# A change to a kernel

A Trainium2 kernel in raw Bass. Each change is traced through the code before it is run; then its result is given, and at the end why.

## The inputs

From the reference program:

~~~python
D_MODEL = 1024
BATCH = 1
SEQ = 256
DEPTH = 2
GRID_W = 64
CTX_LEN = 256
D_MIX = D_MODEL
F_GROUPS = 4
F_GROUP_DIM = 64
F_WIDTH = F_GROUPS * F_GROUP_DIM
MLA_HEADS = 8
QK_NOPE_DIM = 64
QK_ROPE_DIM = 32
V_HEAD_DIM = 64
MLA_WIDTH = MLA_HEADS * V_HEAD_DIM
Q_LORA_RANK = 256
KV_LORA_RANK = 128
CONV_WIDTH = D_MIX - F_WIDTH - MLA_WIDTH
CONV_KERNEL = 31
D_IN = F_WIDTH + Q_LORA_RANK + KV_LORA_RANK + QK_ROPE_DIM + 2 * CONV_WIDTH
SPLITS = (F_WIDTH,
          F_WIDTH + Q_LORA_RANK,
          F_WIDTH + Q_LORA_RANK + KV_LORA_RANK,
          F_WIDTH + Q_LORA_RANK + KV_LORA_RANK + QK_ROPE_DIM)
D_FF = 4 * D_MODEL
N_MOD = 6
ROPE_BASE = 10000.0
ROPE_AXIS_DIM = QK_ROPE_DIM // 2
ATTN_SCALE = (QK_NOPE_DIM + QK_ROPE_DIM) ** -0.5
Q_BLOCK = 128
EPS = 1e-6
DEPTH_2 = 1
N_BRANCH = 3
MIX_W = D_MODEL // 2
RWKV_HEAD = 64
RWKV_HEADS = MIX_W // RWKV_HEAD
RWKV_DECAY_RANK = 64
RWKV_A_RANK = 64
RWKV_G_RANK = 128
RWKV_GN_EPS = RWKV_HEAD * 1e-5
S5_GROUP = 16
def setup_inputs(seed=0):
    out = dict(first_inputs(seed))
    for name, value in second_inputs(seed + 1).items():
        if name != "x":
            out[name + "_2"] = value
    return out
def setup_inputs(seed=0):
    import zlib
    import numpy as np
    out = dict(_drawn_inputs(seed))
    spreads = {}
    factors = {'norm1_g': 3.886,
     'q_norm_g': 8.0,
     'kv_norm_g': 8.0,
     'b_dw': 8.0,
     'conv_ln_g': 4.95,
     'conv_ln_b': 8.0,
     'norm_mix_2': 3.165,
     'rw_w_up_2': 2.75,
     'rw_a0_2': 5.663,
     'rw_k_k_2': 64.0,
     'rw_k_a_2': 7.025,
     'rw_ln_w_2': 37.313,
     'rw_ln_b_2': 41.993,
     's5_a_re_2': 64.0,
     's5_a_im_2': 38.024,
     's5_b_re_2': 52.368,
     's5_b_im_2': 54.104,
     's5_c_re_2': 54.04,
     's5_c_im_2': 52.2,
     's5_log_step_2': 42.744,
     's5_b_glu_2': 64.0,
     'gla_norm_2': 7.646,
     'norm_mem_2': 8.0,
     'norm_xattn_2': 8.0,
     'norm_ffn_2': 17.091,
     'ffn_conv_b_2': 17.455,
     'norm_final_2': 7.968}
    for name, (base, spread) in spreads.items():
        noise = np.random.default_rng([zlib.crc32(name.encode()), seed]).standard_normal(out[name].shape)
        drawn = base * np.exp(spread * noise) if base else spread * noise
        out[name] = __import__('jax').numpy.asarray(drawn.astype(out[name].dtype))
    for name, factor in factors.items():
        out[name] = (out[name] * factor).astype(out[name].dtype)
    return out
~~~

## The kernel

This version passes the check below. Parts that the changes do not touch are left out, as marked.

~~~python
from contextlib import ExitStack
import numpy as np
import concourse.bass as bass
from concourse import mybir
F32 = mybir.dt.float32
ALU = mybir.AluOpType
ACT = mybir.ActivationFunctionType
AX = mybir.AxisListType.X
P = 128
T = 256
D = 1024
KD = D // P
LAYERS = 2
N_MOD = 6 * KD
HEADS, NOPE, ROPE, DV = 8, 64, 32, 64
# ... lines 16 to 25 left out
DFF = 4 * D
ATTN_SCALE = float(NOPE + ROPE) ** -0.5
MIX = 512
RH, RD = 8, 64
CHUNK = 64
NCH = T // CHUNK
# ... lines 32 to 38 left out
TILES_PER_CHUNK = 16
MOD_BLOCKS = N_MOD // 4
MOD_FIRST = 2 * KD // 4
# ... lines 42 to 46 left out
TAPS_EARLY = 46
# ... lines 48 to 57 stand in the diff
        for n in range(cols // P):
            for k in range(rows // P):
                out.append(((name, layer, n, k), array, layer, [(r0 + k * P, P, c0 + n * P, P)]))
    def z_tile(l, n, k):
# ... lines 62 to 69 left out
            return [(k * P, P, F_COLS + (n - 4) * P, P)]
# ... lines 71 to 76 stand in the diff
        for k in range(KD):
# ... lines 78 to 81 left out
    for l in range(LAYERS):
# ... lines 83 to 105 left out
        for n in range(WO_EARLY):
            for k in range(6):
                out.append((("wo", l, n, k), "w_o", l, [(k * P, P, n * P, P)]))
        gemm("pw2", "w_pw2", l, DC, DC)
# ... lines 110 to 117 stand in the diff
        out.append((("gkd", 0, 0, k), "w_in_2", 0, [(k * P, P, GLA0 + 1024, 16)]))
# ... lines 119 to 164 left out
for _n, _l, _c in VECTORS:
# ... lines 166 to 177 stand in the diff
    t["ones"] = np.ones((P, P))
# ... lines 179 to 184 left out
    norm = 1.0 / np.sqrt(T * 64)
    t["cn"] = (np.cos(ang) * norm).reshape(2, P, T).transpose(1, 0, 2).reshape(P, 2 * T)
    t["sn"] = (-np.sin(ang) * norm).reshape(2, P, T).transpose(1, 0, 2).reshape(P, 2 * T)
    pos = np.arange(T)
# ... lines 189 to 191 left out
    rope[64:96, :T] = 1.0
# ... lines 193 to 199 stand in the diff
    t["m_dt"] = (r < c) & (c // 16 == r // 16)
# ... lines 201 to 207 left out
    return np.concatenate([t[n] for n, _ in TABLES], 1).astype(np.float32)
def two_blocks(nc, weights, vectors, table_in, x_in, ctx_in, mem_in, c_in, s5b_in, s5c_in, out):
    stream = weight_stream()
    at = {key: i for i, (key, _, _, _) in enumerate(stream)}
    n_chunks = len(stream) // TILES_PER_CHUNK
    with ExitStack() as ctx:
        def sb(name, shape, dt=F32):
            return ctx.enter_context(nc.sbuf_tensor(name, shape, dt))
        def sem(name):
            return ctx.enter_context(nc.semaphore(name))
        xT = sb("xT", [P, KD, 2 * T])
        hT = sb("hT", [P, KD, 2 * T])
        ring = sb("ring", [P, SLOTS, TILES_PER_CHUNK, P])
        arena = sb("arena", [P, 16, 4 * T])
        aux = sb("aux", [P, 7, 4 * T])
        spare = sb("spare", [P, 4, 4 * T])
        tab = sb("tab", [P, NTAB])
        vec = sb("vec", [P, NCOL])
        modc = sb("modc", [P, LAYERS, N_MOD, 2])
        gain = sb("gain", [P, 2 * LAYERS, KD, 2])
# ... lines 228 to 234 left out
        def table(name):
            a, b = TAB[name]
            return tab[:, a:b]
# ... lines 238 to 242 left out
        flat = arena[:, :, :].rearrange("p a b -> p (a b)")
        hid = flat.rearrange("p (n t) -> p n t", n=DFF // P)
# ... lines 245 to 258 left out
        auxf = aux[:, :, :].rearrange("p a b -> p (a b)")
        sq = auxf[:, 0:4096].rearrange("p (n t) -> p n t", n=8)
# ... lines 261 to 263 left out
        fyT = auxf[:, 5632:6656].rearrange("p (n t) -> p n t", n=2)
# ... lines 265 to 273 stand in the diff
            return spare[:, i, :].rearrange("p (n t) -> p n t", t=T)
        xs = slice(T, 2 * T)
# ... lines 276 to 280 left out
        g_log, g_b = page(7)[:, 0:2, :], page(7)[:, 2:4, :]
# ... lines 282 to 287 left out
        s5b = spare[:, 0, :].rearrange("p (r n c) -> p r n c", r=2, n=S5T)
        s5bb = spare[:, 1, :].rearrange("p (r n c) -> p r n c", r=2, n=S5T)
        s5bt = spare[:, 2, :].rearrange("p (r g m) -> p r g m", r=2, g=4)
        s5c = spare[:, 3, :].rearrange("p (r n c) -> p r n c", r=2, n=S5T)
# ... lines 292 to 296 left out
        r_r, r_k, r_v, r_wg, r_lw, r_a, r_g, r_kk, r_b, r_e, r_at, r_kh, r_rt, r_a2, r_k2, r_bon = [page(i) for i in range(16)]
# ... lines 298 to 321 left out
        landed = [sem(f"slot{s}_landed") for s in range(SLOTS)]
        chunks_used = sem("chunks_used")
        names = ("small_loaded", "x_loaded", "stored", "act_order", "dve_order", "pool_order")
        names += ("silu_c", "squares", "h_ready", "ctx_scaled", "h_ctx_ready", "lora_squares", "cq_ready", "ckv_ready", "kr_turned", "kr_spread",
                  "q_nope", "max_ready", "prob_ready", "sum_ready", "conv_scaled", "conv_done", "conv_centred", "conv_act", "hidden",
# ... lines 327 to 333 stand in the diff
            b, n = plan[key]
            eng.wait_ge(bank_full[b], n)
        def taken(eng, key):
            b, n = plan[key]
            eng.wait_ge(bank_free[b], n)
        def bank(key):
            return ps[:, plan[key][0], :]
        def signaller(eng, order):
            count = {}
            def did(ins, name=None, key=None, wait=True):
                s = bank_free[plan[key][0]] if key is not None else S[name or order]
                at_key = ("bank", plan[key][0]) if key is not None else (name or order)
                ins.then_inc(s, 1)
                if wait:
                    if key is not None:
                        eng.wait_ge(s, plan[key][1])
                    else:
                        count[at_key] = count.get(at_key, 0) + 1
                        eng.wait_ge(s, count[at_key])
                elif key is None:
                    count[at_key] = count.get(at_key, 0) + 1
                return ins
            return did
        def side(l):
            return slice(0, 2 * T) if l == 0 else slice(T, 2 * T)
        def sides(l):
            return (0, 1) if l == 0 else (1,)
# ... lines 361 to 370 left out
        kept_turns = nc.dram_tensor("kept_turns", (P, 4, 2, 4 * T), F32).ap()
# ... lines 372 to 374 left out
        def _(pe):
# ... lines 376 to 379 left out
            def open_bank(key, pool="run"):
                b = pools[pool][turn[pool] % len(pools[pool])]
                turn[pool] += 1
                if uses[b]:
                    pe.wait_ge(bank_free[b], uses[b])
                uses[b] += 1
                plan[key] = (b, uses[b])
                return ps[:, b, :]
            def weight(key, wide=1):
                i = at[key]
                c, j = divmod(i, TILES_PER_CHUNK)
                while state["chunk"] < c:
                    if state["chunk"] >= 0:
                        state["owed"] += 1
                    state["chunk"] += 1
                    n = state["chunk"]
                    pe.wait_ge(landed[n % SLOTS], 16 * (n // SLOTS + 1))
                assert state["chunk"] == c
                if wide > 1:
                    assert j + wide <= TILES_PER_CHUNK
                    return ring[:, c % SLOTS, j:j + wide, :].rearrange("p a b -> p (a b)")
                return ring[:, c % SLOTS, j, :]
            def mm(o_, lhsT, rhs, start=True, stop=True, done=None):
                ins = nc.tensor.matmul(o_, lhsT, rhs, start=start, stop=stop, skip_group_check=True)
                if done is not None:
                    ins.then_inc(bank_full[plan[done][0]], 1)
                elif state["owed"]:
                    ins.then_inc(chunks_used, state["owed"])
                    state["owed"] = 0
            def gemm(name, l, n, K, rhs, o_, key, m=P, ready=None):
                for k in range(K):
                    if ready is not None:
                        ready(k)
                    w = weight((name, l, n, k))
                    mm(o_, w[:, 0:m], rhs(k), k == 0, k == K - 1, key if k == K - 1 else None)
# ... lines 415 to 439 left out
            def norm_stat_step(key, norm, k, s, K=KD):
                if k == 0:
                    open_bank(key, "hold")
                pe.wait_ge(S["squares"], KD * norm + k + 1)
                mm(bank(key)[:, s], ones, sq[:, k, s], k == 0, k == K - 1, key if k == K - 1 else None)
# ... lines 445 to 452 left out
            for l in range(LAYERS):
                s = side(l)
                for i, n in enumerate(Z_ORDER):
                    key = ("z", l, n)
                    sz = slice(0, 2 * T) if n in (2, 3) else s
# ... lines 458 to 464 stand in the diff
                    if l == 0:
# ... lines 466 to 574 left out
                for n in range(2):
                    key = ("pw2", l, n)
                    o_ = open_bank(key)
                    gemm("pw2", l, n, 2, lambda k: cact[:, k, s], o_[:, s], key,
                         ready=lambda k: pe.wait_ge(S["conv_act"], 2 * l + k + 1))
                for n in range(2):
                    taken(pe, ("pw2", l, n))
                for n in range(KD + 2):
                    if n < KD:
# ... lines 584 to 586 left out
                        for k in range(6 if early else 0, KD):
# ... lines 588 to 616 stand in the diff
            def hs(k):
# ... lines 618 to 778 left out
            def product(name, lhs, rhs, needs=()):
                for half in range(2):
                    for nd in needs:
                        taken(pe, (nd, half))
                    blocks((name, half), lhs, rhs, (2 * half, 2 * half + 1))
# ... lines 784 to 924 left out
        def _(act):
# ... lines 926 to 929 left out
            def squares(k, s, src_ready=None):
                if src_ready is not None:
                    taken(act, src_ready)
                did(f(sq[:, k, s], xT[:, k, s], ACT.Square), "squares", wait=False)
# ... lines 934 to 941 left out
            def table_of(func):
                did(f(warm[:, 0:1], eps6, func))
            root(("st", 0), rinv, slice(0, 2 * T), 1.0 / D)
            def mod_rows_out(l, q):
                key = ("modp", l, q)
                finished(act, key)
                did(f(mod_rows[:, q % 2, :], bank(key), ACT.Copy), key=key, wait=False)
            for q in range(MOD_FIRST):
                mod_rows_out(0, q)
            def modulated(norm, l, g, which, s_list):
                for k in range(KD):
                    act.wait_ge(S["scaled"], KD * norm + k + 1)
                    if k == 0:
                        act.wait_ge(S["gains"], norm + 1)
                    for sd in s_list:
# ... lines 957 to 962 stand in the diff
                    root(("st", 2), rinv, slice(0, 2 * T), 1.0 / D)
                if l == 0:
                    modulated(0, 0, 0, 0, (0, 1))
                else:
                    modulated(2, 1, 2, 0, (1,))
                    for k in range(KD):
                        act.wait_ge(S["ctx_scaled"], k + 1)
                        did(f(hT[:, k, 0:T], hT[:, k, 0:T], ACT.Identity, bias=modc[:, 1, k, 0:1], scale=gain[:, 2, k, 0:1]),
                            "h_ctx_ready", wait=False)
# ... lines 972 to 1039 left out
                for k in range(2):
                    act.wait_ge(S["conv_scaled"], 2 * l + k + 1)
                    did(f(cact[:, k, s], conv[:, k, s], ACT.Silu, bias=col("conv_ln_b", l, k),
                          scale=col("conv_ln_g", l, k)), "conv_act")
# ... lines 1044 to 1046 left out
                table_of(ACT.Sqrt)
# ... lines 1048 to 1081 stand in the diff
            def flat2(pg, half):
                return pg[:, 2 * half:2 * half + 2, :].rearrange("p a t -> p (a t)")
            def copied(key, dst, func=ACT.Copy, n=T, m=P, wait=False, **kw):
                finished(act, key)
                did(f(dst, bank(key)[0:m, 0:n], func, **kw), key=key, wait=wait)
# ... lines 1087 to 1168 left out
            def product(name, dst):
                for half in range(2):
                    copied((name, half), flat2(dst, half), n=512)
# ... lines 1172 to 1240 left out
        def _(pool):
            did = signaller(pool, "pool_order")
            for l in range(LAYERS):
# ... lines 1244 to 1247 left out
                for t in range(len(todo)):
                    nk = key_tiles(todo[t][2]) * P
# ... lines 1250 to 1263 stand in the diff
                        S[f"s5_back{g % 2}"], 16)
            for i in range(2):
                pool.wait_ge(S[f"s5_spilled{i}"], 32)
# ... lines 1267 to 1296 left out
        def _(dve):
# ... lines 1298 to 1310 left out
            def scaled(norm, s, key, name="scaled"):
                taken(dve, key)
                did(v.reciprocal(rinv[:, s], rinv[:, s]))
                for k in range(KD):
                    did(v.tensor_tensor(hT[:, k, s], xT[:, k, s], rinv[:, s], ALU.mult), name, wait=False)
# ... lines 1316 to 1322 stand in the diff
                did(ts(q[2], q[2], 1.0 / (2 * np.pi), None, ALU.mult))
# ... lines 1324 to 1342 left out
                did(tt(q[12], q[9], ar, ALU.mult))
# ... lines 1344 to 1379 stand in the diff
            for l in range(LAYERS):
# ... lines 1381 to 1460 left out
                taken(dve, ("cvar", l))
# ... lines 1462 to 1469 stand in the diff
                            ss = slice(sd * T, (sd + 1) * T)
                            ins = v.scalar_tensor_tensor(xT[:, n, ss], bank(key)[:, ss],
                                                         modc[:, l, gate + n, sd:sd + 1], xT[:, n, ss], ALU.mult, ALU.add)
                            did(ins, key=key if sd == 1 else None, wait=False)
                residual("wo", 2 * KD)
# ... lines 1475 to 1483 stand in the diff
                return pg[:, 2 * half:2 * half + 2, :].rearrange("p a t -> p (a t)")
# ... lines 1485 to 1491 left out
            for k in range(KD):
                did(stt(hT[:, k, xs], xT[:, k, xs], both[:, k:k + 1], rinv2[:, 0:T], ALU.mult, ALU.mult), "h2_ready", wait=False)
# ... lines 1494 to 1517 left out
            did(stt(g_tmp[:, :, :], g_log[:, :, :], -1.0, g_log[:, :, :], ALU.mult, ALU.max), "gla_dve")
# ... lines 1519 to 1526 stand in the diff
# ... lines 1527 to 1610 left out
            for n in range(4):
                did(stt(r_bon[:, n, :], r_r[:, n, :], col("rw_r_k_2", 0, n), r_k[:, n, :], ALU.mult, ALU.mult),
# ... lines 1613 to 1620 stand in the diff
                recip(flat2(r_e, half))
# ... lines 1622 to 1752 left out
            for k in range(KD):
                did(stt(xT[:, k, xs], xT[:, k, xs], col("norm_final_2", 0, k), rinv[:, xs], ALU.mult, ALU.mult), "result",
                    wait=False)
        @block.sync
# ... lines 1757 to 1763 stand in the diff
            for c in range(n_first):
                sp.dma_start(ring[:, c, :, :], weights[c, :, :, :]).then_inc(landed[c], 16)
            with sp.Fori(1, n_chunks // SLOTS) as i:
                for c in range(SLOTS):
                    sp.wait_ge(chunks_used, i * SLOTS + (c - SLOTS + 1))
                    sp.dma_start(ring[:, c, :, :], weights[i * SLOTS + c, :, :, :]).then_inc(landed[c], 16)
            sp.wait_ge(S["result"], KD)
            sp.dma_start(out, xT[:, :, T:2 * T]).then_inc(S["stored"], 16)
            sp.wait_ge(S["stored"], 16)
# ... lines 1773 to 1776 left out
    for key, array, layer, pieces in weight_stream():
# ... lines 1778 to 1784 left out
        parts, width = [], 0
# ... lines 1786 to 1823 left out
    for name, order in (("s5_b_re_2", (0, 1, 2)), ("s5_b_im_2", (0, 1, 2)), ("s5_c_re_2", (0, 2, 1)), ("s5_c_im_2", (0, 2, 1))):
# ... lines 1825 to 1833 left out
    out = nc.dram_tensor("result", (P, KD, T), F32, kind="ExternalOutput").ap()
# ... lines 1835 to 1839 left out
~~~

## The check

Each version is built for the chip and then run in the instruction-level simulator with its race detector on. The run must end, and the outputs must be finite and agree with the reference within bounds. A version can fail by a data race, a semaphore race, a deadlock, NaN or inf, wrong values, a read of memory that it has not written, or a refusal by the build. The simulator fills memory that was never written with NaN and refuses most reads of bytes that still belong to an earlier tile. The race detector takes semaphore waits and drains, with what follows from them, as order. Queue order serves between TensorE's matmuls and transposes, except in the row-tile case below; on another engine it does not order a compute instruction's write after an earlier compute instruction's read, whatever the distance. It also counts as data races, when nothing orders them, two engines on one PSUM bank and 32-partition quadrant, reads included; two matmuls from different row tiles of one tiling mode into one bank and quadrant; and two Pool instructions in which different Q7 cores both read or both write the same 16 partitions, the cores being counted from each operand's start partition. A wait on an engine's compute instruction covers its earlier compute instructions. Most reads of SBUF or PSUM bytes last written under another tensor's name are refused, padding included.

## Change 1, to the kernel above

~~~diff
--- before.py
+++ after.py
@@ -48,10 +48,24 @@
 BRANCH_ORDER = [(n, b) for n in range(3) for b in (1, 2)] + [(n, 0) for n in range(3)]
 BRANCH_ORDER += [(n, b) for n in range(3, D // 128) for b in (1, 2, 0)]
 LAG = 3
-SLOTS = 5
+SLOTS = 4
 ROUND = 12582912.0
 TWO_PI = 6.2831850
 DECAY = float(np.exp(-0.5))
+PAIRS1 = DFF // P // 2
+PAIRS2 = KD // 2
+PRODUCTS = (("a11", "b11"), ("a12", "b21"), ("s4", "b22"), ("s1", "t1"), ("s3", "t3"), ("s2", "t2"), ("a22", "t4"))
+PLACE = {"p1": 0, "p2": 1, "p3": 2, "p5": 3, "p7": 4, "p6": 5, "p4": 6}
+ROLES = {"a11": 0, "a12": 1, "s1": 2, "a22": 3}
+SUMS = {"s2": 0, "s3": 1, "s4": 2}
+def mlp_order(l):
+    halves = 2 if l == 0 else 1
+    per = PAIRS1 // halves
+    out = []
+    for hf in range(halves):
+        out += [("m1", hf, p, 0, 1) for p in range(hf * per, hf * per + per)]
+        out += [("m2", hf, p, g, per // 4) for p in range(PAIRS2) for g in range(per // 4)]
+    return out
 def weight_stream():
     out = []
     def gemm(name, array, layer, rows, cols, n_tiles=None, r0=0, c0=0):
@@ -71,6 +85,9 @@
         return [(k * P, P, A_COLS + (n - 6) * P, P)]
     def aligned():
         while len(out) % 4:
+            out.append((("pad", len(out)), None, 0, []))
+    def whole():
+        while len(out) % TILES_PER_CHUNK:
             out.append((("pad", len(out)), None, 0, []))
     def mod(l, q):
         aligned()
@@ -110,8 +127,16 @@
         for n in range(KD):
             for k in range(6 if n < WO_EARLY else 0, KD):
                 out.append((("wo", l, n, k), "w_o", l, [(k * P, P, n * P, P)]))
-        gemm("mlp1", "w_mlp1", l, D, DFF)
-        gemm("mlp2", "w_mlp2", l, DFF, D)
+        whole()
+        for what, hf, p, g, n in mlp_order(l):
+            for role in range(4):
+                for j in range(4):
+                    c = 2 * p + role // 2
+                    if what == "m1":
+                        r, array = j + 4 * (role % 2), "w_mlp1"
+                    else:
+                        r, array = 2 * (4 * (n * hf + g) + j) + role % 2, "w_mlp2"
+                    out.append(((what, l, hf, p, g, role, j), array, l, [(r * P, P, c * P, P)]))
     gemm("glain", "w_in_2", 0, D, 1024, c0=GLA0)
     gemm("glago", "w_in_2", 0, D, MIX, c0=GLA0 + 1024 + 16)
     for k in range(KD):
@@ -166,12 +191,13 @@
     COL[_n, _l or 0] = NCOL
     NCOL += _c
 TABLES = [("ident", P), ("ones", P), ("headones", P), ("dft", 2 * P), ("cn", 2 * T), ("sn", 2 * T), ("rope", 2 * T),
-          ("scan", 4 * T), ("eye", 64), ("m_d", 64), ("m_dt", 64), ("m_o", 64), ("m_lt", 64), ("m_le", 64),
-          ("pos", T), ("pick", 2), ("quarter", 1), ("eps6", 1), ("eps12", 1), ("epsgn", 1), ("eps5", 1)]
+          ("scan", T), ("eye", 64), ("m_d", 64), ("m_dt", 64), ("m_o", 64), ("m_lt", 64), ("m_le", 64),
+          ("pick", 2), ("quarter", 1), ("eps6", 1), ("eps12", 1), ("epsgn", 1), ("eps5", 1), ("pos", T)]
 TAB, NTAB = {}, 0
 for _n, _c in TABLES:
     TAB[_n] = (NTAB, NTAB + _c)
     NTAB += _c
+NTAB -= T
 def tables():
     t = {}
     t["ident"] = np.eye(P)
@@ -193,7 +219,7 @@
     rope[64:96, T:] = np.concatenate([np.cos(ang), np.cos(ang)], 0)
     rope[96:128, T:] = np.concatenate([-np.sin(ang), np.sin(ang)], 0)
     t["rope"] = rope
-    t["scan"] = np.broadcast_to((np.arange(4 * T) % CHUNK != 0).astype(float), (P, 4 * T))
+    t["scan"] = np.broadcast_to((np.arange(T) % CHUNK != 0).astype(float), (P, T))
     r, c = (np.arange(P) % 64)[:, None], np.arange(64)[None, :]
     t["eye"] = (r == c)
     t["m_d"] = (c < r) & (c // 16 == r // 16)
@@ -265,9 +291,45 @@
         mod_rows = fyT
         roped = auxf[:, 6656:7168]
         small2 = sb("small2", [P, 20, 16])
+        sums = sb("sums", [P, 2, 3, 512])
         pend = sb("pend", [P, 4, NCH])
         gend = sb("gend", [P, 2, NCH])
         raw = sb("raw", [P, 2, T + 1])
+        rawf = raw[:, :, :].rearrange("p a t -> p (a t)")
+        quads = [(l,) + step for l in range(LAYERS) for step in mlp_order(l)]
+        quad_chunk = [at[(what, l, hf, p, g, 0, 0)] // TILES_PER_CHUNK for l, what, hf, p, g, _ in quads]
+        quad_first = {(l, hf, what, p, g): n for n, (l, what, hf, p, g, _) in enumerate(quads)}
+        def width(l):
+            return T if l == 0 else T // 2
+        def half_a(l):
+            return slice(0, T) if l == 0 else slice(T, T + P)
+        def half_b(l):
+            return slice(T, 2 * T) if l == 0 else slice(T + P, 2 * T)
+        def h_form(l, f):
+            if l == 0:
+                return spare[:, f, :].rearrange("p (j t) -> p j t", t=T)
+            return hT[:, 2 * f:2 * f + 2, 0:T].rearrange("p a (b t) -> p a b t", t=P)
+        def h_form_tile(l, f, j):
+            if l == 0:
+                return spare[:, f, j * T:(j + 1) * T]
+            return hT[:, 2 * f + j // 2, (j % 2) * P:(j % 2) * P + P]
+        def h_quarter(l, i, tokens):
+            a = hT[:, 4 * i:4 * i + 4, tokens]
+            return a if l == 0 else a.rearrange("p (a b) t -> p a b t", b=2)
+        def hid_tile(l, n):
+            w = 2 * width(l)
+            return flat[:, n * w:(n + 1) * w]
+        def hid_form(l, f, kp):
+            w = width(l)
+            o_ = 8 * T * 2 * 2 + (4 * kp + f) * w
+            return flat[:, o_:o_ + w]
+        def scratch(l, i):
+            w = width(l)
+            if l == 0:
+                return auxf[:, 4096 + i * w:4096 + (i + 1) * w]
+            if i < 4:
+                return rawf[:, i * w:(i + 1) * w]
+            return auxf[:, 6144 + (i - 4) * w:6144 + (i - 3) * w]
         def page(i):
             return arena[:, i, :].rearrange("p (n t) -> p n t", t=T)
         def spage(i):
@@ -327,7 +389,7 @@
                   "x1_square", "x1_root", "h2_ready", "s5_loaded", "mem_loaded", "mem_squares", "mem_ready", "mem_kept", "mem_back", "scaled",
                   "gla_dve", "gla_act", "gla_done", "s5_act", "s5_dve", "s5_turn", "s5_tabs", "s5_scanned", "s5_states", "s5_states_v", "s5_spilled0", "s5_spilled1", "s5_back0", "s5_back1",
                   "s5_gelu", "y_s5_ready", "rw_shifted", "rw_squash", "rw_dve", "rw_act", "y_rw_ready", "merged",
-                  "xmax", "xprob", "fconv", "fsilu", "fgate", "gains", "conv_first", "result")
+                  "pos_loaded", "h_half", "h_forms", "quad_sums", "first_product", "hid_forms", "x_next", "xmax", "xprob", "fconv", "fsilu", "fgate", "gains", "conv_first", "result")
         S = {n: sem(n) for n in names}
         plan = {}
         def finished(eng, key):
@@ -458,7 +520,7 @@
                     o_ = open_bank(key)
                     def ready(k, i=i, n=n, l=l):
                         if i == 0:
-                            pe.wait_ge(S["h_ready"], KD * 2 * l + k + 1)
+                            pe.wait_ge(S["h_ready"], KD * l + k + 1)
                         if n == 2 and l == 1:
                             pe.wait_ge(S["h_ctx_ready"], k + 1)
                     gemm("z", l, n, KD, lambda k: hT[:, k, sz], o_[:, sz], key, ready=ready)
@@ -588,29 +650,64 @@
                             mm(o_[:, s], weight(("wo", l, n, k)), hT[:, k, s], k == 0, k == KD - 1, key if k == KD - 1 else None)
                     if n >= 2:
                         norm_stat_step(("st", 2 * l + 1), 2 * l + 1, n - 2, s)
-                for n in range(DFF // P):
-                    key = ("m1", l, n)
-                    o_ = open_bank(key)
-                    def ready(k, n=n, l=l):
+                per = PAIRS1 // (2 if l == 0 else 1)
+                last_half = 1 if l == 0 else 0
+                def h_act(form, j, first, l=l):
+                    if form == "b11":
+                        if first:
+                            pe.wait_ge(S["h_half"], (16 if l else 0) + j + 1)
+                        return hT[:, j, half_a(l)]
+                    if form in ("b21", "b22"):
+                        if first:
+                            pe.wait_ge(S["h_half"], (16 if l else 0) + (8 if form == "b22" and l == 0 else 4) + j + 1)
+                        return hT[:, 4 + j, half_a(l) if form == "b21" else half_b(l)]
+                    f = ("t1", "t3", "t2", "t4").index(form)
+                    if first and j == 0:
+                        pe.wait_ge(S["h_forms"], 4 * l + f + 1)
+                    return h_form_tile(l, f, j)
+                def hid_act(form, kp, hf, first, l=l):
+                    w = width(l)
+                    done = PAIRS1 * l + per * hf + kp + 1
+                    if form in ("b11", "b21", "b22"):
+                        if first and form == "b11":
+                            pe.wait_ge(S["hidden"], done)
+                        o_ = hid_tile(l, 2 * kp + (form != "b11"))
+                        return o_[:, w:2 * w] if form == "b22" else o_[:, 0:w]
+                    if first and form == "t1":
+                        pe.wait_ge(S["hid_forms"], done)
+                    return hid_form(l, ("t1", "t3", "t2", "t4").index(form), kp)
+                def stat_of_x(n, l=l):
+                    if l == 0:
+                        norm_stat_step(("st", 2), 2, n, slice(0, 2 * T))
+                    else:
                         if n == 0:
-                            pe.wait_ge(S["h_ready"], KD * (2 * l + 1) + k + 1)
-                    gemm("mlp1", l, n, KD, lambda k: hT[:, k, s], o_[:, s], key, ready=ready)
-                for n in range(KD + 2):
-                    if n < KD:
-                        key = ("m2", l, n)
-                        o_ = open_bank(key)
-                        def ready(k, n=n, l=l):
-                            if n == 0:
-                                pe.wait_ge(S["hidden"], DFF // P * l + k + 1)
-                        gemm("mlp2", l, n, DFF // P, lambda k: hid[:, k, s], o_[:, s], key, ready=ready)
-                    if n >= 2 and l == 0:
-                        norm_stat_step(("st", 2), 2, n - 2, slice(0, 2 * T))
-                    if n >= 2 and l == 1:
-                        k = n - 2
-                        if k == 0:
                             open_bank(("st", 4), "hold")
-                        pe.wait_ge(S["squares"], KD * 4 + 2 * k + 2)
-                        mm(bank(("st", 4)), ones, sq[:, k, :], k == 0, k == KD - 1, ("st", 4) if k == KD - 1 else None)
+                        pe.wait_ge(S["squares"], KD * 4 + 2 * n + 2)
+                        mm(bank(("st", 4)), ones, sq[:, n, :], n == 0, n == KD - 1, ("st", 4) if n == KD - 1 else None)
+                for what, hf, p, g, groups in mlp_order(l):
+                    n_quad = quad_first[l, hf, what, p, g]
+                    w = width(l)
+                    for i, (wf, af) in enumerate(PRODUCTS):
+                        b, o = divmod(i * w, 512)
+                        key = (what, l, hf, p, b)
+                        if g == 0 and o == 0:
+                            open_bank(key)
+                        closes = g == groups - 1 and (o + w == 512 or i == 6)
+                        for j in range(4):
+                            rhs = h_act(af, j, hf == 0 and p == 0) if what == "m1" else hid_act(af, 4 * g + j, hf, p == 0)
+                            if wf in ROLES:
+                                lhsT = weight((what, l, hf, p, g, ROLES[wf], j))
+                            else:
+                                lhsT = sums[:, n_quad % 2, SUMS[wf], j * P:(j + 1) * P]
+                            if i == 2 and j == 0:
+                                pe.wait_ge(S["quad_sums"], n_quad + 1)
+                            mm(bank(key)[:, o:o + w], lhsT, rhs, g == 0 and o == 0 and j == 0, g == groups - 1 and j == 3,
+                               key if closes and j == 3 else None)
+                    if what == "m2" and hf == last_half and g == 0 and p:
+                        stat_of_x(2 * p - 2)
+                        stat_of_x(2 * p - 1)
+                stat_of_x(KD - 2)
+                stat_of_x(KD - 1)
             pools["run"].append(7)
             gate_list = iter([("gateA", n, n) for n in range(14)] + [("gateB", n, 14 + n) for n in range(4)]
                              + [("gateC", n, 18 + n) for n in range(6)])
@@ -957,6 +1054,20 @@
                         o_ = hT[:, k, sd * T:(sd + 1) * T]
                         did(f(o_, o_, ACT.Identity, bias=modc[:, l, which + k, sd:sd + 1], scale=gain[:, g, k, sd:sd + 1]),
                             "h_ready" if sd == 1 else None, wait=False)
+            def modulated_halves(l):
+                norm = 2 * l + 1
+                act.wait_ge(S["gains"], norm + 1)
+                order = [(k, 0) for k in range(KD)] + [(k, 1) for k in (4, 5, 6, 7, 0, 1, 2, 3)] if l == 0 else [(k, 1) for k in range(KD)]
+                for k, sd in order:
+                    act.wait_ge(S["scaled"], KD * norm + k + 1)
+                    o_ = hT[:, k, sd * T:(sd + 1) * T]
+                    did(f(o_, o_, ACT.Identity, bias=modc[:, l, 3 * KD + k, sd:sd + 1], scale=gain[:, norm, k, sd:sd + 1]),
+                        "h_half", wait=False)
+            def first_product(l, what, hf, p):
+                key = (what, l, hf, p, 0)
+                finished(act, key)
+                w = width(l)
+                did(f(scratch(l, 3), bank(key)[:, 0:w], ACT.Copy), "first_product", wait=False)
             for l in range(LAYERS):
                 s = side(l)
                 if l == 1:
@@ -1048,34 +1159,53 @@
                 for n in range(KD):
                     squares(n, s, ("wo", l, n))
                 root(("st", 2 * l + 1), rinv, s, 1.0 / D)
-                modulated(2 * l + 1, l, 2 * l + 1, 3 * KD, sides(l))
-                if l == LAYERS - 1:
+                modulated_halves(l)
+                if l == 0:
                     did(f(small2[:, 0, :], cols("s5_log_step_2", 0, S5T), ACT.Exp), "s5_act")
                     act.wait_ge(S["s5_dve"], 1)
                     did(f(small2[:, 1, :], small2[:, 13, :], ACT.Exp))
                     act.wait_ge(S["s5_dve"], 2)
                     did(f(small2[:, 5, :], small2[:, 4, :], ACT.Sin, scale=TWO_PI))
                     did(f(small2[:, 7, :], small2[:, 6, :], ACT.Sin, scale=TWO_PI, bias=table("quarter")), "s5_act")
-                for n in range(DFF // P):
-                    finished(act, ("m1", l, n))
-                    did(f(hid[:, n, s], bank(("m1", l, n))[:, s], ACT.Relu), key=("m1", l, n), wait=False)
-                    if l == LAYERS - 1 and n % 6 == 5 and n // 6 < 4:
-                        g = n // 6
-                        act.wait_ge(S["s5_turn"], g + 1)
-                        if g >= 2:
-                            act.wait_ge(S[f"s5_spilled{g % 2}"], 16)
-                        did(f(aux[:, 3 + 2 * (g % 2), :], aux[:, 0, :], ACT.Sin, scale=TWO_PI))
-                        did(f(aux[:, 2 + 2 * (g % 2), :], aux[:, 1, :], ACT.Sin, scale=TWO_PI, bias=table("quarter")), "s5_tabs")
-                        act.dma_start(kept_turns[:, g, :, :], aux[:, 2 + 2 * (g % 2):4 + 2 * (g % 2), :]).then_inc(
-                            S[f"s5_spilled{g % 2}"], 16)
-                if l == LAYERS - 1:
-                    for i in range(2):
-                        act.wait_ge(S[f"s5_spilled{i}"], 32)
-                table_of(ACT.Sqrt)
-                for n in range(KD):
-                    squares(n, slice(0, 2 * T) if l == 0 else s, ("m2", l, n))
+                last_bank = 3 if l == 0 else 1
+                def relu_squared(hf, p, l=l):
+                    q = p - hf * (PAIRS1 // 2)
+                    two = flat[:, q * 4 * width(l):(q + 1) * 4 * width(l)]
+                    did(f(two, two, ACT.Relu))
+                    did(f(two, two, ACT.Square), "hidden", wait=False)
+                def squares_of_x(n, l=l):
+                    act.wait_ge(S["x_next"], 2 * KD * l + (KD if l == 0 else 0) + n + 1)
+                    squares(n, slice(0, 2 * T) if l == 0 else side(l))
                     if l == 1:
                         did(f(sq[:, n, 0:T], xT[:, n, xs], ACT.Square, scale=col("final_norm_g", 0, n)), "squares", wait=False)
+                before = None
+                for what, hf, p, g, groups in mlp_order(l):
+                    if g < groups - 1:
+                        continue
+                    if before is not None:
+                        taken(act, (before[0], l, before[1], before[2], last_bank))
+                    if before is not None and before[0] == "m1":
+                        relu_squared(*before[1:])
+                    if l == 0 and what == "m2" and hf == 1 and p == 0:
+                        for i in range(2):
+                            act.wait_ge(S[f"s5_spilled{i}"], 32)
+                        table_of(ACT.Sqrt)
+                    if l == 1 and what == "m2" and p == 0:
+                        table_of(ACT.Sqrt)
+                    if before is not None and before[0] == "m2" and hf == (1 if l == 0 else 0) and what == "m2":
+                        squares_of_x(2 * p - 2)
+                        squares_of_x(2 * p - 1)
+                    if l == 0 and what == "m2" and hf == 0:
+                        act.wait_ge(S["s5_turn"], p + 1)
+                        if p:
+                            act.wait_ge(S[f"s5_spilled{(p - 1) % 2}"], 16 * ((p - 1) // 2 + 1))
+                        did(f(aux[:, 3, :], aux[:, 0, :], ACT.Sin, scale=TWO_PI))
+                        did(f(aux[:, 2, :], aux[:, 1, :], ACT.Sin, scale=TWO_PI, bias=table("quarter")), "s5_tabs")
+                        act.dma_start(kept_turns[:, p, :, :], aux[:, 2:4, :]).then_inc(S[f"s5_spilled{p % 2}"], 16)
+                    first_product(l, what, hf, p)
+                    before = (what, hf, p)
+                squares_of_x(KD - 2)
+                squares_of_x(KD - 1)
             def rooted(key, dst, scale, eps, n=2 * T):
                 finished(act, key)
                 did(f(dst, bank(key)[:, 0:n], ACT.Sqrt, bias=table(eps), scale=scale), key=key)
@@ -1250,14 +1380,25 @@
                     pool.wait_ge(S["sum_ready"], len(steps(0)) * l + t + 1)
                     did(nc.gpsimd.tensor_scalar(prob[:, t % 4, 0:nk], prob[:, t % 4, 0:nk], small[:, 3, t:t + 1], None,
                                                 ALU.mult), "prob_ready", wait=False)
+                if l == 0:
+                    finished(pool, ("pv", 0, HEADS // 2 - 1))
+                    pool.dma_start(auxf[:, 6656:6656 + T], table_in[:, NTAB:NTAB + T]).then_inc(S["pos_loaded"], 16)
                 if l == LAYERS - 1:
                     finished(pool, ("pv", 1, HEADS // 2 - 1))
                     pool.dma_start(spare[:, 0, :], s5b_in).then_inc(S["s5_loaded"], 16)
                     pool.dma_start(spare[:, 3, :], s5c_in).then_inc(S["s5_loaded"], 16)
-                for n in range(DFF // P):
-                    taken(pool, ("m1", l, n))
-                    did(nc.gpsimd.tensor_tensor(hid[:, n, s], hid[:, n, s], hid[:, n, s], ALU.mult), "hidden", wait=False)
-            finished(pool, ("m2", 1, KD - 1))
+                per = PAIRS1 // (2 if l == 0 else 1)
+                for p in range(PAIRS1):
+                    w, kp = width(l), p % per
+                    pool.wait_ge(S["hidden"], PAIRS1 * l + p + 1)
+                    b11, b12 = hid_tile(l, 2 * kp)[:, 0:w], hid_tile(l, 2 * kp)[:, w:2 * w]
+                    b21, b22 = hid_tile(l, 2 * kp + 1)[:, 0:w], hid_tile(l, 2 * kp + 1)[:, w:2 * w]
+                    t1, t3, t2, t4 = (hid_form(l, f, kp) for f in range(4))
+                    did(nc.gpsimd.tensor_tensor(t1, b12, b11, ALU.subtract))
+                    did(nc.gpsimd.tensor_tensor(t3, b22, b12, ALU.subtract), wait=False)
+                    did(nc.gpsimd.tensor_tensor(t2, b22, t1, ALU.subtract))
+                    did(nc.gpsimd.tensor_tensor(t4, b21, t2, ALU.subtract), "hid_forms", wait=False)
+            finished(pool, ("m2", 1, 0, PAIRS2 - 1, 1))
             def turns_back(g):
                 for i in range(2):
                     pool.dma_start(s5_cs[g % 2][i], kept_turns[:, g, i, :].rearrange("p (n t) -> p n t", t=T)).then_inc(
@@ -1316,7 +1457,7 @@
             q = [small2[:, i, :] for i in range(20)]
             ar, ai = cols("s5_a_re_2", 0, S5T), cols("s5_a_im_2", 0, S5T)
             tt, ts, stt = v.tensor_tensor, v.tensor_scalar, v.scalar_tensor_tensor
-            def s5_parameters():
+            def s5_numbers():
                 dve.wait_ge(S["s5_act"], 1)
                 did(tt(q[2], q[0], ai, ALU.mult))
                 did(tt(q[13], q[0], ar, ALU.mult), "s5_dve")
@@ -1344,36 +1485,41 @@
                 did(tt(q[14], q[8], ai, ALU.mult))
                 did(tt(q[12], q[12], q[14], ALU.subtract))
                 did(tt(q[12], q[12], q[10], ALU.mult))
-                def turns(g):
-                    if g:
-                        dve.wait_ge(S["s5_tabs"], g)
-                    pos = table("pos").unsqueeze(1).to_broadcast([P, 4, T])
-                    hi = q[15][:, 4 * g:4 * g + 4].unsqueeze(2).to_broadcast([P, 4, T])
-                    lo = q[16][:, 4 * g:4 * g + 4].unsqueeze(2).to_broadcast([P, 4, T])
-                    a, r = (aux[:, i, :].rearrange("p (n t) -> p n t", t=T) for i in range(2))
-                    did(tt(a, pos, hi, ALU.mult))
-                    did(ts(r, a, ROUND, -ROUND, ALU.add, ALU.add))
-                    did(tt(a, a, r, ALU.subtract))
-                    did(tt(r, pos, lo, ALU.mult))
-                    did(tt(a, a, r, ALU.add))
-                    did(ts(r, a, ROUND, -ROUND, ALU.add, ALU.add))
-                    did(tt(a, a, r, ALU.subtract))
-                    did(stt(r, a, -1.0, a, ALU.mult, ALU.min), "s5_turn")
-                for g in range(4):
-                    turns(g)
-                dve.wait_ge(S["s5_loaded"], 32)
-                w_re, w_im = aux[:, 6, 0:512], aux[:, 6, 512:1024]
+            def turns(g):
+                if g:
+                    dve.wait_ge(S["s5_tabs"], g)
+                else:
+                    dve.wait_ge(S["pos_loaded"], 16)
+                pos = auxf[:, 6656:6656 + T].unsqueeze(1).to_broadcast([P, 4, T])
+                hi = q[15][:, 4 * g:4 * g + 4].unsqueeze(2).to_broadcast([P, 4, T])
+                lo = q[16][:, 4 * g:4 * g + 4].unsqueeze(2).to_broadcast([P, 4, T])
+                a, r = (aux[:, i, :].rearrange("p (n t) -> p n t", t=T) for i in range(2))
+                did(tt(a, pos, hi, ALU.mult))
+                did(ts(r, a, ROUND, -ROUND, ALU.add, ALU.add))
+                did(tt(a, a, r, ALU.subtract))
+                did(tt(r, pos, lo, ALU.mult))
+                did(tt(a, a, r, ALU.add))
+                did(ts(r, a, ROUND, -ROUND, ALU.add, ALU.add))
+                did(tt(a, a, r, ALU.subtract))
+                did(stt(r, a, -1.0, a, ALU.mult, ALU.min), "s5_turn")
+            def s5_inputs(part):
+                w_re, w_im = aux[:, 5, 0:512], aux[:, 5, 512:1024]
                 w_re = w_re.rearrange("p (n c) -> p n c", n=S5T)
                 w_im = w_im.rearrange("p (n c) -> p n c", n=S5T)
                 f_re = q[11].unsqueeze(2).to_broadcast([P, S5T, 32])
                 f_im = q[12].unsqueeze(2).to_broadcast([P, S5T, 32])
-                did(tt(w_re, s5b[:, 0, :, :], f_re, ALU.mult))
-                did(tt(w_im, s5b[:, 1, :, :], f_im, ALU.mult))
-                did(tt(s5bb[:, 0, :, :], w_re, w_im, ALU.subtract))
-                did(tt(w_re, s5b[:, 1, :, :], f_re, ALU.mult))
-                did(tt(w_im, s5b[:, 0, :, :], f_im, ALU.mult))
-                did(tt(s5bb[:, 1, :, :], w_re, w_im, ALU.add), "s5_dve")
-                did(ts(s5c[:, 1, :, :], s5c[:, 1, :, :], -1.0, None, ALU.mult), "s5_dve")
+                if part == 0:
+                    dve.wait_ge(S["s5_loaded"], 32)
+                    did(tt(w_re, s5b[:, 0, :, :], f_re, ALU.mult))
+                    did(tt(w_im, s5b[:, 1, :, :], f_im, ALU.mult))
+                    did(tt(s5bb[:, 0, :, :], w_re, w_im, ALU.subtract))
+                elif part == 1:
+                    did(tt(w_re, s5b[:, 1, :, :], f_re, ALU.mult))
+                    did(tt(w_im, s5b[:, 0, :, :], f_im, ALU.mult))
+                    did(tt(s5bb[:, 1, :, :], w_re, w_im, ALU.add), "s5_dve")
+                else:
+                    did(ts(s5c[:, 1, :, :], s5c[:, 1, :, :], -1.0, None, ALU.mult), "s5_dve")
+            quad_done = [0]
             did(v.memset(cs[:, :, 2:32], 0.0), "silu_c")
             scaled(0, slice(0, 2 * T), ("st", 0))
             mods(0, 0, 0, 4 * MOD_FIRST)
@@ -1462,8 +1608,58 @@
                 did(v.reciprocal(rinv2[:, s], rinv2[:, s]))
                 for k in range(2):
                     did(v.tensor_tensor(conv[:, k, s], conv[:, k, s], rinv2[:, s], ALU.mult), "conv_scaled")
+                def weight_sums(n):
+                    c, b = quad_chunk[n], n % 2
+                    dve.wait_ge(landed[c % SLOTS], 16 * (c // SLOTS + 1))
+                    if n >= 2:
+                        dve.wait_ge(chunks_used, quad_chunk[n - 2] + 1)
+                    a11, a12, a21, a22 = (ring[:, c % SLOTS, 4 * i:4 * i + 4, :].rearrange("p a b -> p (a b)") for i in range(4))
+                    s2, s3, s4 = (sums[:, b, i, :] for i in range(3))
+                    did(tt(s3, a11, a21, ALU.subtract))
+                    did(tt(a21, a21, a22, ALU.add))
+                    did(tt(s2, a21, a11, ALU.subtract))
+                    did(tt(s4, a12, s2, ALU.subtract), "quad_sums", wait=False)
+                def combined(l, what, hf, p):
+                    w = width(l)
+                    quad_done[0] += 1
+                    def product(name):
+                        b, o = divmod(PLACE[name] * w, 512)
+                        return bank((what, l, hf, p, b))[:, o:o + w]
+                    def of(name):
+                        return (what, l, hf, p, PLACE[name] * w // 512)
+                    if what == "m1":
+                        q = p - hf * (PAIRS1 // 2)
+                        c11, c12 = hid_tile(l, 2 * q)[:, 0:w], hid_tile(l, 2 * q)[:, w:2 * w]
+                        c21, c22 = hid_tile(l, 2 * q + 1)[:, 0:w], hid_tile(l, 2 * q + 1)[:, w:2 * w]
+                    else:
+                        c11, c12, c21, c22 = (scratch(l, 4 + i) for i in range(4))
+                    u2, u3, u4, p1 = (scratch(l, i) for i in range(4))
+                    dve.wait_ge(S["first_product"], quad_done[0])
+                    did(tt(c11, p1, product("p2"), ALU.add), key=of("p2") if l == 0 else None)
+                    finished(dve, of("p6"))
+                    did(tt(u2, p1, product("p6"), ALU.add))
+                    did(tt(u3, u2, product("p7"), ALU.add), key=of("p7") if l == 0 else None)
+                    did(tt(u4, u2, product("p5"), ALU.add))
+                    did(tt(c12, u4, product("p3"), ALU.add))
+                    did(tt(c22, u3, product("p5"), ALU.add), key=of("p5"))
+                    finished(dve, of("p4"))
+                    did(tt(c21, u3, product("p4"), ALU.add), key=of("p4"))
+                    if what == "m2":
+                        for i in range(2):
+                            n = 2 * p + i
+                            if l == 0:
+                                for sd in range(2):
+                                    ss = slice(sd * T, (sd + 1) * T)
+                                    did(stt(xT[:, n, ss], scratch(l, 4 + 2 * i + sd), modc[:, l, 5 * KD + n, sd:sd + 1], xT[:, n, ss],
+                                            ALU.mult, ALU.add), "x_next" if sd else None, wait=False)
+                            else:
+                                c_ = auxf[:, 6144 + 2 * i * w:6144 + 2 * (i + 1) * w]
+                                did(stt(xT[:, n, xs], c_, modc[:, l, 5 * KD + n, 1:2], xT[:, n, xs], ALU.mult, ALU.add), "x_next",
+                                    wait=False)
                 def residual(name, gate):
                     for n in range(KD):
+                        if n >= KD - 2:
+                            weight_sums(quad_first[l, 0, "m1", 0, 0] + n - (KD - 2))
                         key = (name, l, n)
                         finished(dve, key)
                         for sd in sides(l):
@@ -1475,9 +1671,27 @@
                 if l == 1:
                     gains(1, 4 * KD, "norm2_g", 3)
                 scaled(2 * l + 1, s, ("st", 2 * l + 1))
-                if l == LAYERS - 1:
-                    s5_parameters()
-                residual("m2", 5 * KD)
+                dve.wait_ge(S["h_half"], 16 if l == 0 else 16 + KD)
+                b11, b12 = h_quarter(l, 0, half_a(l)), h_quarter(l, 0, half_b(l))
+                b21, b22 = h_quarter(l, 1, half_a(l)), h_quarter(l, 1, half_b(l))
+                t1, t3, t2, t4 = (h_form(l, i) for i in range(4))
+                did(tt(t1, b12, b11, ALU.subtract), "h_forms")
+                did(tt(t3, b22, b12, ALU.subtract), "h_forms")
+                did(tt(t2, b22, t1, ALU.subtract), "h_forms")
+                did(tt(t4, b21, t2, ALU.subtract), "h_forms")
+                if l == 0:
+                    s5_numbers()
+                first = quad_first[l, 0, "m1", 0, 0]
+                end = first + len(mlp_order(l))
+                for n, (what, hf, p, g, groups) in enumerate(mlp_order(l), first):
+                    if g == groups - 1:
+                        combined(l, what, hf, p)
+                    if n + 2 < end:
+                        weight_sums(n + 2)
+                    if l == 0 and what == "m2" and hf == 0 and g == 0:
+                        turns(p)
+                    if l == 1 and what == "m2" and p == 0 and g < 3:
+                        s5_inputs(g)
             def recip(a):
                 did(v.reciprocal(a, a))
             def flat2(pg, half):
@@ -1519,8 +1733,9 @@
             did(ts(g_b[:, :, :], g_log[:, :, :], 0.0, None, ALU.min))
             dve.wait_ge(S["gla_act"], 1)
             did(tt(g_log[:, :, :], g_b[:, :, :], g_tmp[:, :, :], ALU.subtract))
-            did(v.tensor_tensor_scan(g_b[:, :, :].rearrange("p a t -> p (a t)"), table("scan")[:, 0:2 * T],
-                                     g_log[:, :, :].rearrange("p a t -> p (a t)"), 0.0, ALU.mult, ALU.add), "gla_dve")
+            for n in range(2):
+                did(v.tensor_tensor_scan(g_b[:, n, :], table("scan"), g_log[:, n, :], 0.0, ALU.mult, ALU.add),
+                    "gla_dve" if n else None)
             dve.wait_ge(S["gla_act"], 2)
             did(v.tensor_copy(gend[:, :, :], g_log[:, :, :].rearrange("p i (c t) -> p i c t", t=CHUNK)[:, :, :, CHUNK - 1]))
             for n in range(4):
@@ -1613,8 +1828,9 @@
                     "rw_dve" if n == 3 else None)
             for half in range(2):
                 finished(dve, ("kks", half))
-            did(v.tensor_tensor_scan(r_b[:, :, :].rearrange("p a t -> p (a t)"), table("scan"),
-                                     r_lw[:, :, :].rearrange("p a t -> p (a t)"), 0.0, ALU.mult, ALU.add), "rw_dve")
+            for n in range(4):
+                did(v.tensor_tensor_scan(r_b[:, n, :], table("scan"), r_lw[:, n, :], 0.0, ALU.mult, ALU.add),
+                    "rw_dve" if n == 3 else None)
             did(tt(r_a2[:, :, :], r_b[:, :, :], r_lw[:, :, :], ALU.subtract), "rw_dve")
             for half in range(2):
                 taken(dve, ("kks", half))
@@ -1757,7 +1973,7 @@
         def _(sp):
             sp.dma_start(xT[:, :, 0:T], ctx_in).then_inc(S["x_loaded"], 16)
             sp.dma_start(xT[:, :, T:2 * T], x_in).then_inc(S["x_loaded"], 16)
-            sp.dma_start(tab[:, :], table_in).then_inc(S["small_loaded"], 16)
+            sp.dma_start(tab[:, :], table_in[:, 0:NTAB]).then_inc(S["small_loaded"], 16)
             sp.dma_start(vec[:, :], vectors).then_inc(S["small_loaded"], 16)
             sp.dma_start(cs_raw[:, :, :], c_in).then_inc(S["small_loaded"], 16)
             n_first = min(SLOTS, n_chunks)
~~~

### Trace

1. The hunks, in order.
- `SLOTS` 5→4; Strassen-Winograd tables; `mlp_order`.
- `whole()` pads the weight stream to a chunk; mlp tiles become 16-tile quads.
- `scan` is T wide, and `pos` moves last and out of `tab`.
- New `sums`; helper views over spare, hT, arena, aux and raw; new semaphores.
- PE: `h_ready` count is KD*l; seven products per quad.
- ACT: `modulated_halves`, `first_product`, `relu_squared`, `squares_of_x`, and turns moved to layer 0.
- Pool: loads pos and builds hidden forms.
- DVE: `weight_sums`, `combined`, forms of h, turns and s5 split up, scans per row.
- SP loads `table_in[:, 0:NTAB]`.

2. Space. The ring loses 16*128*4 = 8192 bytes per partition. `sums` adds 2*3*512*4 = 12288. `tab` loses 768 scan columns and 256 pos columns, 4096 bytes. The net change is 0, so an SBUF fit that held still holds.

3. Algebra. Stream roles: role 0 is rows j, column 2p (a11); role 1 is rows 4+j (a12); roles 2 and 3 are column 2p+1. `a21 += a22` makes s1 in role 2, matching `ROLES`. s2 = s1-a11, s3 = a11-a21, s4 = a12-s2. t1 = b12-b11, t3 = b22-b12, t2 = b22-t1, t4 = b21-t2, the opposite sign to the usual, and `c21 = u3 + p4` matches that sign. c12 = u2+p5+p3 and c22 = u3+p5 are right. For m2, r = 2*(4*(n*hf+g)+j)+role%2, with n = 2 at layer 0; hf=1,g=0,j=0 gives row tile 16, the first of the second half. The residual is added once per half, which is linear.

4. PSUM layout. Layer 0, w=256: products 0,1 | 2,3 | 4,5 | 6 in four banks. Layer 1, w=128: 0..3 | 4..6. Only `g == 0 and o == 0 and j == 0` starts. Does a neighbour in the bank accumulate stale data? The Trainium skill's PSUM page says the first flagged matmul clears the bits of the whole 2 KiB bank, and an unflagged one overwrites where the bit is clear. The neighbour's first write overwrites, and later g accumulate. Correct.

5. Bank release. Layer 0 frees bank 0 at c11, bank 2 at u3 after u2 has read p6, bank 1 at c22, bank 3 at c21. Layer 1 frees bank 0 at c22 and bank 1 at c21. One increment per use, each after the last read. ACT reads p1 before DVE reads p2, because DVE waits `first_product`; `quad_done` runs 1..24 at layer 0 (16 m1, 8 m2), as does ACT. ACT writes scratch 3 for the next pair only after `taken(... last_bank)`. At most one PSUM operand is in each DVE instruction.

6. Weight sums. The a21 write follows the s3 read with a wait. PE waits `quad_sums >= n+1` at product 2, before s4 and s1. Sums buffer n%2 is rewritten after `chunks_used >= quad_chunk[n-2]+1`, raised by the first matmul of a later chunk, so PE has finished quad n-2. SP can overwrite the slot only after PE finishes, and PE waited for DVE.

7. Can `weight_sums` inside `residual("wo")` deadlock? With first chunk c, the call at n=6 needs c landed, thus `chunks_used >= c-3`; at n=7 it needs c-2. PE can finish wo 7 and the stat of column 5 using DVE results of columns 0..5. Even if chunk c-1 held only a `done` matmul, the following stat matmul carries `owed`. It is met. In the loop, `weight_sums(n+2)` needs only PE's first matmul of quad n+1. At the m1→m2 change that matmul needs hidden pair 0, long ready.

8. h counts. Layer 0: order sd0 k0..7 gives 1..8, sd1 k4..7 gives 9..12, then k0..3. b21 waits 4+j+1 and b22 waits 8+j+1; both match. Layer 1: 16+4+j+1 covers both b21 and b22. DVE waits 16, then 24. Only norms 0 and 2 now raise `h_ready`, so KD*l+k+1 is right where printed.

9. Hidden region. Layer 0: 16 tiles of 512 fill columns 0..8191; forms start at 8*256*4 = 8192 and end at 16384. Layer 1: 32 of 256, and 64 forms of 128, the same. Half 1 overwrites tiles only after its own bank is full, which follows PE's m2 half 0, which waited for Pool's forms. Pool's t3 is not waited singly, but t2's order wait counts it. ACT's `hidden` at 16l+p+1 matches Pool and PE.

10. Could the next `combined` overwrite scratch 4..7 while the unwaited residual op still reads them on DVE? Queue order would not cover that. Between them lies a `weight_sums`, whose s3 is waited and so covers earlier DVE work. Near the end, layer 0 pair 2 closes at end-3, n+2 = end-1 < end, so it still runs. At layer 1 there are more groups between. Closed.

11. x_next: layer 0 gives 8 per half, and the squares wait 8+n+1; layer 1 waits 16+n+1. PE's `stat_of_x` after the first quad of pair p needs squares 2p-2 and 2p-1, from `combined(p-1)`. ACT takes these at pair p before its first product. No cycle.

12. Turns. DVE group g waits `s5_tabs >= g`; ACT waits `s5_turn >= p+1` and the preceding spill before reusing aux 2..3. Both spills are waited to 32 before squares reach sq (aux 0..3) in half 1. `s5_numbers` waits on ACT's small ops that follow `modulated_halves`, which DVE has already let finish. s5 work rows move to aux 5, clear of layer 1's scratch at 6144..6655.

13. pos. After the decrement NTAB is pos's start, so `table_in[:, NTAB:NTAB+T]` names it, provided the DRAM input has the full width; that declaration is left out. The destination is the `roped` range after the last pv; DVE waits 16. The scans are per row with a mask that resets at column 0, one named increment each, so counts stay.

14. Layer 1 scratch in raw uses 512 of 514 columns, the two pad columns 0 and 257 included. Where raw's first column is filled is left out. The run pool's size is left out too; layer 0 m2 needs four banks open at once.

15. Forecast: the riskiest printed access is the rewrite of `sums` and a21 beside PE, closed by `dve.wait_ge(chunks_used, quad_chunk[n - 2] + 1)` and `pe.wait_ge(S["quad_sums"], n_quad + 1)`. No printed line yields a fault; the remaining risk lies in the left-out lines of steps 13 and 14. The version should pass.

Verdict before the run: it passes the check (chance of passing: 75 in 100).

### Result

The version passed the check. It also gave the right result on a Trainium2 chip.

## Why change 1 passed

A near version deadlocked:

~~~text
DeadlockException: Deadlock detected!
simulate(): machine quiescent with 49 timeline(s) still parked — deadlock:
  core 0 I-10601: parked on SemWait { wait: SyncWait { sync_type: semaphore, id: 120, ant_name: Some("chunks_used"), wait_mode: sem_ge_imm, wait_value: Some(86), wait_reg: None }, receive_overhead_ns: 7 }
  core 0 I-13256: parked on SemWait { wait: SyncWait { sync_type: semaphore, id: 120, ant_name: Some("chunks_used"), wait_mode: sem_ge_reg, wait_value: None, wait_reg: Some("SP_tmp_13205") }, receive_overhead_ns: 0 }
[cut]
~~~

From that version to this one:

~~~diff
--- before.py
+++ after.py
@@ -1187,4 +1187,13 @@
                     if before is not None and before[0] == "m1":
                         relu_squared(*before[1:])
+                    if l == 0 and what == "m2" and hf == 1 and p == 0:
+                        for i in range(2):
+                            act.wait_ge(S[f"s5_spilled{i}"], 32)
+                        table_of(ACT.Sqrt)
+                    if l == 1 and what == "m2" and p == 0:
+                        table_of(ACT.Sqrt)
+                    if before is not None and before[0] == "m2" and hf == (1 if l == 0 else 0) and what == "m2":
+                        squares_of_x(2 * p - 2)
+                        squares_of_x(2 * p - 1)
                     if l == 0 and what == "m2" and hf == 0:
                         act.wait_ge(S["s5_turn"], p + 1)
@@ -1195,13 +1204,4 @@
                         act.dma_start(kept_turns[:, p, :, :], aux[:, 2:4, :]).then_inc(S[f"s5_spilled{p % 2}"], 16)
                     first_product(l, what, hf, p)
-                    if before is not None and before[0] == "m2" and hf == (1 if l == 0 else 0) and what == "m2":
-                        squares_of_x(2 * p - 2)
-                        squares_of_x(2 * p - 1)
-                    if l == 0 and what == "m2" and hf == 1 and p == 0:
-                        for i in range(2):
-                            act.wait_ge(S[f"s5_spilled{i}"], 32)
-                        table_of(ACT.Sqrt)
-                    if l == 1 and what == "m2" and p == 0:
-                        table_of(ACT.Sqrt)
                     before = (what, hf, p)
                 squares_of_x(KD - 2)
~~~

The easiest place to break is the interleaving of the `m2` quads with the norm statistics. In the last half, PE issues `stat_of_x(2 * p - 2)` right after quad g == 0 of pair p, for p of 1 or more, and that waits on `squares`. Bank 0 of pair p is signalled full only when `g == groups - 1`, with `groups` 2 at layer 0 and 4 at layer 1, so later in PE's order. `first_product(l, what, hf, p)` waits for that bank. ACT must therefore issue `squares_of_x(2 * p - 2)` first, as the passing version does; its input comes from `combined` of pair p - 1.

The near version put `first_product` first. ACT then waits for PE's last group, while PE waits for ACT's squares: a cycle, first met at layer 0, half 1, pair 1. DVE, past `combined` of pair 0, stops in `weight_sums(n + 2)`, whose `dve.wait_ge(chunks_used, quad_chunk[n - 2] + 1)` needs PE's next quad. That likely is I-10601 on `chunks_used` (86); I-13256, with `SP_tmp_13205`, is likely SP's ring refill. Both look like victims; the printed part names neither ACT's nor PE's wait. The moved spill waits and `table_of` close no cycle in the code. The rule, two in-order queues each waiting on the other's later work, comes from the code; the message confirms a deadlock.

The trace in hindsight. Step 11 decided it: "ACT takes these at pair p before its first product. No cycle." is exactly the order that the near version reversed. It did not spell out that bank 0 fills only at the last group, which is what makes the order necessary. Step 7 looked at `weight_sums` without the `squares` waits between quads; step 11 covers them. Recounts agree: 8192 + 4096 bytes freed against 12288 added, `quad_done` 24 at layer 0, `h_half` 16 then 24, forms ending at column 16384. Steps 13 and 14 left open the table input's width, raw's first column and the run pool's size, all on left-out lines; the pass settles them for this check, and the separate chip run gave the right result.

To carry over. When statistics matmuls are interleaved among the groups of an accumulating product, check that the engine feeding them issues that work before it waits for a bank which fills only at the last group.
